# A change to a kernel

A Trainium2 kernel in raw Bass. Each change is traced through the code before it is run; then its result is given, and at the end why.

## The inputs

From the reference program:

~~~python
D_MODEL = 1024
BATCH = 1
SEQ = 256
DEPTH = 1
GRID_W = 64
CTX_LEN = 256
D_MIX = D_MODEL
CONV_CH = D_MIX // 2
CONV_WIDTH = 31
N_HEADS = 8
HEAD_DIM = (D_MIX - CONV_CH) // N_HEADS
ATTN_W = N_HEADS * HEAD_DIM
NA_ROWS = 8
NA_COLS = 16
QB_W = 16
KB_W = 32
N_EXPERTS = 16
D_EXPERT = 2048
EC_FACTOR = 2
N_MOD = 6
EPS = 1e-6
NEG_INF = -1e30
W_IN_COLS = 2 * CONV_CH + 3 * ATTN_W
DEPTH_2 = 2
CHUNK = 64
Q_BLOCK = 128
N_A_LAYERS = DEPTH_2 // 2
N_B_LAYERS = DEPTH_2 - N_A_LAYERS
NEG = -1e30
A_HEADS = 16
A_HEAD_DIM = D_MODEL // A_HEADS
IDX_HEADS = 8
IDX_DIM = 64
TOPK_MAX = 256
A_IN_COLS = A_HEADS * A_HEAD_DIM + 2 * A_HEAD_DIM + IDX_HEADS * IDX_DIM + IDX_DIM + IDX_HEADS
N_BUCKETS = 32
MAX_DISTANCE = 128
B_HEADS = 16
QK_NOPE = 64
QK_ROPE = 32
QK_DIM = QK_NOPE + QK_ROPE
V_DIM = 64
KV_LORA = 256
Q_LORA = 384
ROPE_THETA = 10000.0
D_FF = 4 * D_MODEL
_drawn_inputs = setup_inputs
def setup_inputs(seed=0):
    out = dict(first_inputs(seed))
    for name, value in second_inputs(seed + 1).items():
        if name != "x":
            out[name + "_2"] = value
    return out
def setup_inputs(seed=0):
    import zlib
    import numpy as np
    out = dict(_drawn_inputs(seed))
    spreads = {}
    factors = {'norm_mix_g': 3.491,
     'conv_b': 2.843,
     'conv_ln_g': 3.9,
     'conv_ln_b': 3.824,
     'rpb': 5.154,
     'norm_ffn_g': 2.805,
     'a_q_norm_2': 8.0,
     'a_k_norm_2': 8.0,
     'kv_norm_2': 8.0,
     'kv_lora_norm_2': 8.0,
     'k_norm_2': 8.0,
     'b_attn_norm_2': 8.0,
     'b_q_lora_norm_2': 8.0,
     'b_q_norm_2': 8.0}
    for name, (base, spread) in spreads.items():
        noise = np.random.default_rng([zlib.crc32(name.encode()), seed]).standard_normal(out[name].shape)
        drawn = base * np.exp(spread * noise) if base else spread * noise
        out[name] = jnp.asarray(drawn.astype(out[name].dtype))
    for name, factor in factors.items():
        out[name] = (out[name] * factor).astype(out[name].dtype)
    return out
~~~

## The kernel

This version passes the check below. Parts that the changes do not touch are left out, as marked.

~~~python
from contextlib import ExitStack
import numpy as np
import concourse.bass as bass
from concourse import mybir
F32 = mybir.dt.float32
F32R = mybir.dt.float32r
ALU = mybir.AluOpType
ACT = mybir.ActivationFunctionType
AX = mybir.AxisListType.X
P = 128
T = 256
NT = T // P
D = 1024
KD = D // P
# ... lines 15 to 17 left out
GRID_W = 64
# ... lines 19 to 22 left out
NA_ROWS, NA_COLS = 8, 16
HD = 64
RPB_R, RPB_C = 2 * NA_ROWS - 1, 2 * NA_COLS - 1
L_CTX = 256
N_EXP = 16
# ... lines 28 to 35 left out
N_BUCKETS = 32
REL = 2 * T - 1
QK_NOPE, QK_ROPE, QK_DIM = 64, 32, 96
# ... lines 39 to 41 left out
SLOT = 4096
# ... lines 43 to 48 left out
V_C, V_CC, V_MIX, V_FFN, V_A, V_KV, V_B, V_MLP = 0, 8, 16, 24, 32, 40, 48, 56
V_CB, V_LG, V_LB, V_KVL, V_QL, V_AQ, V_AK, V_KN, V_QN, V_END = 72, 76, 80, 84, 86, 89, 90, 91, 92, 93
# ... lines 51 to 72 left out
def bucket_rows():
    half, exact = N_BUCKETS // 2, N_BUCKETS // 4
# ... lines 75 to 80 left out
class Banks:
    def __init__(self, full, free, chunk_used):
        self.full, self.free, self.chunk_used = full, free, chunk_used
        self.fills, self.signals, self.at, self.last, self.marks = [0] * 8, [0] * 8, {}, 7, {}
    def add(self, name, chunk=None, among=range(8)):
# ... lines 86 to 88 left out
        self.last = b
# ... lines 90 to 96 left out
    def filled(self, name):
        b, _, n, chunk = self.at[name]
        return (self.full[b], n) if chunk is None else (self.chunk_used, chunk + 1)
# ... lines 100 to 107 left out
    def wait_all_free(self, eng, mark, among=range(8)):
        for b, n in enumerate(self.marks[mark]):
            if n and b in among:
# ... lines 111 to 113 left out
        self.eng, self.sem, self.n, self.turn = eng, sem, 0, 0
# ... lines 115 to 122 left out
def two_blocks(nc, I, out, rel_scratch):
    ctx = ExitStack()
    with ctx:
# ... lines 126 to 128 left out
        def sem(name):
            if name not in sems:
                sems[name] = ctx.enter_context(nc.semaphore(name))
            return sems[name]
        REGIONS = {"ring": [SLOTS, SLOT], "xn": [NT, D], "feat": [4096], "big": [6144], "mid": [4096], "low": [4096],
# ... lines 134 to 138 left out
        x = sb("x", [P, NT, D])
        brow = sb("brow", [P, 3, 512])
        vT = sb("vT", [P, V_END])
# ... lines 142 to 144 left out
        A1 = sb("A1", [P, 2, KD])
        A2 = sb("A2", [P, KD])
        B2 = sb("B2", [P, KD])
        wr = sb("wr", [P, KD, N_EXP])
        kn_bc = sb("kn_bc", [P, QK_ROPE])
        qn_bc = sb("qn_bc", [P, QK_ROPE])
# ... lines 151 to 167 left out
        ctxt = cut(low, 0, NT, D)
# ... lines 169 to 171 left out
        g1bc, g2y = cut(low, 0, D), low[:, 1024:1536]
# ... lines 173 to 188 left out
        G, Gw, gfin = cut(big, 0, NT, 512), cut(big, 1024, NT, 512), cut(big, 2048, D)
# ... lines 190 to 207 left out
        ckr, dq = cut(xnf, 0, NT, KV_LORA + QK_ROPE), cut(xnf, 576, NT, Q_LORA)
# ... lines 209 to 211 left out
        q_squares, k_squares = cut(browf, 0, NT, HEADS // 2, QK_DIM), cut(prob, 0, NT * HEADS, QK_NOPE)
# ... lines 213 to 218 left out
        w_mod, w_in, w_out = I["w_mod"][0], I["w_in"][0], I["w_out"][0]
        chunks = []
        def chunk(src):
            chunks.append(src)
            return len(chunks) - 1
        def mod_chunk(r, kp):
            return chunk(w_mod[2 * P * kp:2 * P * (kp + 1), 2048 * r:2048 * (r + 1)].rearrange("(k p) n -> p k n", p=P))
        mods = {(0, kp): mod_chunk(0, kp) for kp in range(4)}
# ... lines 227 to 234 stand in the diff
        chunks += [None] * (PER_EXP * N_EXP)
        FIRST_SPLIT = len(chunks)
        A_CUTS = [(1024, 1536), (1536, A_COLS), (0, 512), (512, 1024)]
        pa_c = [chunk(cols(I["a_w_in_2"][0], a, b)) for a, b in A_CUTS]
        wo2 = [chunk(cols(I["a_w_o_2"][0], 512 * n, 512 * (n + 1))) for n in range(2)]
        first_mlp = [len(chunks)]
        chunks += [None] * (2 * N_FC)
        dkv_c, dq_c = chunk(cols(I["w_dkv_2"], 0, KV_LORA + QK_ROPE)), chunk(cols(I["b_w_dq_2"][0], 0, Q_LORA))
        ukv_c = chunk(cols(I["w_ukv_2"], 0, HEADS * 2 * HD))
        uq_c = [chunk(cols(I["b_w_uq_2"][0], 768 * n, 768 * (n + 1))) for n in range(2)]
        wo3 = [chunk(cols(I["b_w_o_2"][0], 512 * n, 512 * (n + 1))) for n in range(2)]
# ... lines 246 to 249 left out
        def mlp_src(layer, c, down):
            if down:
                return I["mlp_w_down_2"][layer, bass.ds(c * FC, FC), :].rearrange("(k p) n -> p k n", p=P)
            return I["mlp_w_up_2"][layer, :, bass.ds(c * FC, FC)].rearrange("(k p) n -> p k n", p=P)
        early_split = list(proj.values())
# ... lines 255 to 261 left out
        def high_slot(n):
            return EARLY + early_split.index(n) % 2 if n < FIRST_EXP else (slot(n) + RAW) % SLOTS
        def loads(n):
            return slot_full[slot(n)], 16 * sum(1 for m in range(n + 1) if slot(m) == slot(n))
        def last_user(n, s):
            return max([m + 1 for m in range(n) if slot(m) == s or m in early_split and high_slot(m) == s], default=0)
        def split_no(n):
            return early_split.index(n) if n < FIRST_EXP else len(early_split) + n - FIRST_SPLIT
        def held(n, k):
            return ring[:, slot(n), :].rearrange("p (k n) -> p k n", k=k)
        def held_as(n, src):
            k, w = src.shape[1], src.shape[2]
            return ring[:, slot(n), 0:k * w].rearrange("p (k n) -> p k n", k=k)
        def loaded(n, width):
            return ring[:, slot(n), 0:width]
        def high(n, width):
            return ring_r[:, high_slot(n), 0:width]
        def low_part(n, width):
            return ring_r[:, slot(n), 0:width]
        def split_as(n, k, width):
            return tuple(v(n, k * width).rearrange("p (k n) -> p k n", k=k) for v in (high, low_part))
        def width_of(n):
            return SLOT if chunks[n] is None else chunks[n].shape[1] * chunks[n].shape[2]
        slot_full = [sem(f"slot_full{s}") for s in range(SLOTS)]
        chunk_used = sem("chunk_used")
        banks = Banks([sem(f"bank_full{b}") for b in range(8)], [sem(f"bank_free{b}") for b in range(8)], chunk_used)
        def group(*names, chunk=None, among=range(8)):
            for i, name in enumerate(names):
                banks.add(name, chunk if i == len(names) - 1 else None, among)
# ... lines 291 to 307 stand in the diff
        N_AT = 16
        MODS_AT = (2, 5, 8, 11)
        def attention_groups(pre, n, among=range(8)):
            group(f"{pre}S0", f"{pre}S1", among=among)
            for i in range(n + 1):
                if i + 2 < n:
                    group(f"{pre}S{i + 2}", among=among)
                if i < n:
                    group(f"{pre}T{i}", among=among)
                if i:
                    group(f"{pre}O{i - 1}", among=among)
        group("mod2", among=[7], chunk=mods[2, 3])
        attention_groups("na", N_AT, unmodded)
        group("modT2", "bc2", "bc3")
        def out_groups(name, cs):
            for n in range(2):
                group(f"{name}0{n}")
            for n in range(2):
                group(f"{name}1{n}", chunk=cs[n])
        out_groups("wo", wo1)
        banks.mark("sums")
        group(*(f"x2T{i}" for i in range(4)), "lg", "affT", "mkT", "pos", among=range(4))
        banks.mark("experts")
        group(*(f"hT{i}" for i in range(4)), among=range(6))
        for i in range(2):
            group(f"pa{i}0", f"pa{i}1", chunk=pa_c[i])
        group("qiT0", "qiT1", "wi", "kkT", "ix0", "ix1", "ix2", "ix3", "ix4", "ix5")
        for i in range(2, 4):
            group(f"pa{i}0", f"pa{i}1", chunk=pa_c[i])
        group(*(f"q2T{i}" for i in range(4)))
        attention_groups("sa", N_AT)
        out_groups("ao", wo2)
        group(*(f"m0T{i}" for i in range(4)))
        banks.mark("mlp0")
        group(*(f"bT{i}" for i in range(4)), among=range(6))
        group("ckr0", "ckr1", chunk=dkv_c)
        group("dq0", "dq1", chunk=dq_c)
        group("ckvT")
        group(*(f"ukv{t}{n}" for t in range(NT) for n in range(4)), chunk=ukv_c)
        group("dqT0", "dqT1")
        for n in range(2):
            group(*(f"uq{t}{2 * n + m}" for t in range(NT) for m in range(2)), chunk=uq_c[n])
        group(*(f"k3T{i}" for i in range(8)), *(f"q3T{i}" for i in range(8)))
        attention_groups("la", N_AT)
        out_groups("bo", wo3)
        group(*(f"m1T{i}" for i in range(4)))
# ... lines 354 to 359 left out
        def sparse_heads(i):
            first = 4 * (i % 8 // 2) + i % 2
            return slice(first, first + 3, 2)
        in_parts = [f"{g}{i}" for g, n in (("hT", 4), ("m0T", 4), ("bT", 4), ("bTq", 4)) for i in range(n)]
        in_parts += ["ckvT", "dqT0", "dqT1"] + [f"m1T{i}" for i in range(4)]
        def hi_out(name):
            return sem("hi_out"), in_parts.index(name) + 1
# ... lines 367 to 384 left out
        def drained(name):
            b, n, _, _ = banks.at[name]
            return banks.free[b], n + 1
        def bk(name):
            return bank[banks.bank(name)]
        GATE, UP, MISC, TURN = bank[0], bank[1], bank[2], bank[3]
        SUM = bank[4:8]
        def mvec(m, who, k):
            n = 2 * m + k // 4
            return modT[:, n // 4, k % 4, n % 4, who:who + 1]
        norms = {n: tuple(stat(NT) for _ in range(3)) for n in ("rx", "rc", "r2", "rf", "ra", "rm0", "rb", "rm1", "rkv", "rq", "rkr")}
# ... lines 396 to 403 left out
        kr, kr2 = (stat(NT * QK_ROPE).rearrange("p (t c) -> p t c", t=NT) for _ in range(2))
        block = ctx.enter_context(nc.Block())
        @block.sync
        def _(sp):
            def stream(n, src, reuse=0, turn=0):
                if last_user(n, slot(n)):
                    sp.wait_ge(chunk_used, last_user(n, slot(n)) + turn)
                sp.dma_start(held_as(n, src), src).then_inc(slot_full[slot(n)], 16)
            sp.dma_start(con[:, :], I["constants"]).then_inc(sem("ld_con"), 16)
            sp.dma_start(x[:, :, :], I["x"][0].rearrange("(t p) d -> p t d", p=P)).then_inc(sem("ld_x"), 16)
            for n in range(proj["a"] + 1):
                stream(n, chunks[n])
            sp.dma_start(ctxt, I["ctx"][0].rearrange("(t p) d -> p t d", p=P)).then_inc(sem("ld_ctx"), 16)
            for n in range(proj["a"] + 1, FIRST_EXP):
                stream(n, chunks[n])
            def expert_src(e, i):
                if i < 8:
                    w = I["w_gate" if i < 4 else "w_up"][0, e, 2 * P * (i % 4):2 * P * (i % 4 + 1), :]
                else:
                    w = I["w_down"][0, e, 4 * P * (i - 8):4 * P * (i - 7), :]
# ... lines 424 to 448 left out
        def _(pool):
            pool.memset(brow[:, 0:2, :], 0.0).then_inc(sem("brow_zero"), 1)
            pool.memset(brow2, 0.0).then_inc(sem("brow_zero"), 1)
            for v, g in ((V_KN, I["k_norm_2"].rearrange("(a d) -> a d", a=1)), (V_QN, I["b_q_norm_2"])):
                pool.dma_start(v_rows[v:v + 1, 0:QK_DIM], g).then_inc(sem("ld_gains"), 16)
                pool.dma_start(v_rows[v:v + 1, QK_DIM:P], g[:, 0:P - QK_DIM]).then_inc(sem("ld_gains"), 16)
            def weights_low(n):
                width = width_of(n)
                pool.wait_ge(sem("w_high"), split_no(n) + 1)
                pool.tensor_tensor(low_part(n, width), loaded(n, width), high(n, width).bitcast(F32), ALU.subtract)\
                    .then_inc(sem("w_low_in"), 1)
            rpb = I["rpb"]
            def bias_rows(qr):
                for h in range(NA_HEADS):
                    p0 = GRID_W * (1 - qr % 2)
                    src = bass.AP(rpb.tensor, (h * RPB_R + NA_ROWS - 1 - qr) * RPB_C + NA_COLS - GRID_W,
# ... lines 465 to 471 stand in the diff
            pool.wait_ge(sem("x1"), 1)
            gf = I["norm_final_g"].rearrange("(a d) -> a d", a=1)
            pool.dma_start(gfin, gf.to_broadcast([P, D])).then_inc(sem("ld_gfin"), 16)
            pool.wait_ge(sem("xf"), NT)
            pool.wait_ge(sem("rel_saved"), 16)
            pool.dma_start(strips, bass.AP(rel_scratch.tensor, 0, [[1, P], [REL, HEADS], [1, 384]]))\
                .then_inc(sem("ld_strips"), 16)
            pool.wait_ge(sem("ld_strips"), 16)
            for t in range(NT):
# ... lines 481 to 483 left out
                pool.tensor_tensor(b, strips[:, :, P * (1 - t):P * (1 - t) + n],
                                   selm[:, t, 0:n].unsqueeze(1).to_broadcast([P, HEADS, n]), ALU.add).then_inc(sem("sa_bias"), 1)
# ... lines 486 to 488 left out
        def _(act):
            link = Link(act, sem("act_order"))
            def rows(v, src, r):
                act.dma_start(v_rows[v:v + r, :], src.rearrange("(r c) -> r c", c=P)).then_inc(sem("ld_rows"), 16)
            for v, c in ((V_C, I["c"][0]), (V_CC, I["c_ctx"])):
                act.dma_start(v_rows[v:v + 8, :], c.rearrange("(r c) -> r c", c=P)).then_inc(sem("ld_c"), 16)
            rows(V_MIX, I["norm_mix_g"][0], 8)
            rows(V_FFN, I["norm_ffn_g"][0], 8)
            rows(V_A, I["a_attn_norm_2"][0], 8)
            rows(V_KV, I["kv_norm_2"], 8)
            rows(V_B, I["b_attn_norm_2"][0], 8)
            rows(V_MLP, I["mlp_norm_2"].rearrange("l d -> (l d)"), 16)
            rows(V_CB, I["conv_b"][0], 4)
            rows(V_LG, I["conv_ln_g"][0], 4)
            rows(V_LB, I["conv_ln_b"][0], 4)
            rows(V_KVL, I["kv_lora_norm_2"], 2)
            rows(V_QL, I["b_q_lora_norm_2"][0], 3)
            for v, name in ((V_AQ, "a_q_norm_2"), (V_AK, "a_k_norm_2")):
                for half in range(2):
                    act.dma_start(v_rows[v:v + 1, HD * half:HD * (half + 1)], I[name]).then_inc(sem("ld_rows"), 16)
            act.dma_start(onehot[0:N_BUCKETS, :], I["bucket_rows"]).then_inc(sem("ld_rel"), 16)
            act.dma_start(rel_tab[0:N_BUCKETS, :], I["rel_bias_2"]).then_inc(sem("ld_rel"), 16)
            act.dma_start(cw_rows[0:TAPS, :], I["conv_w"][0]).then_inc(sem("ld_cw"), 16)
            act.wait_ge(sem("brow_zero"), 2)
            b_mod = I["b_mod"][0].rearrange("(r j c) -> j r c", r=3, j=4)
# ... lines 514 to 522 stand in the diff
                ss, rs, _ = norms[name]
                for t in range(NT):
                    for w in ready(t) if ready else ():
                        act.wait_ge(*w)
                    link(act.activation(junk[:, t, 0:width], src[:, t, 0:width], ACT.Square, accum_out=ss[:, t:t + 1]))
                    act.activation(rs[:, t:t + 1], ss[:, t:t + 1], ACT.Sqrt, bias=eps, scale=1.0 / width)\
                        .then_inc(sem(name + "_root"), 1)
            def residual_done(name):
# ... lines 531 to 533 left out
            act.activation(sc[:, :, 0:2].rearrange("p k w -> p w k"),
                           vT[:, 0:2 * KD].rearrange("p (w k) -> p w k", w=2), ACT.Silu).then_inc(sem("silu_c"), 1)
            act.wait_ge(sem("eps"), 1)
            act.wait_ge(sem("ld_x"), 16)
            rms("rx", x, xn, D)
            act.wait_ge(*drained("rel"))
            act.dma_start(rel_scratch, rel_rows[0:HEADS, :]).then_inc(sem("rel_saved"), 16)
            def weights_high(n, b=0):
                width = width_of(n)
                full, count = loads(n)
                act.wait_ge(full, b * (16 * 6 // RAW) + count)
                if last_user(n, high_slot(n)):
                    act.wait_ge(chunk_used, b * 6 + last_user(n, high_slot(n)))
                act.activation(high(n, width), loaded(n, width), ACT.Copy).then_inc(sem("w_high"), 1)
            def inputs_high(who, name):
                for i in range(4):
                    act.wait_ge(*banks.filled(f"{name}{i}"))
                    if who:
                        act.wait_ge(*banks.filled("cT3"))
                    for k in (2 * i, 2 * i + 1):
# ... lines 554 to 568 stand in the diff
                               ACT.Sigmoid).then_inc(banks.drain_sem(f"g{i}"), 1)
            weights_high(proj["k"])
            for i in range(2):
                act.wait_ge(*banks.filled(f"q{i}"))
                act.activation(qT1[:, 2 * i:2 * i + 2, :].rearrange("p a (t b) -> p (a t) b", t=NT)[:, :, ::-1],
                               bk(f"q{i}")[:, :].rearrange("p (a b) -> p a b", a=4), ACT.Copy, scale=HD ** -0.5).then_inc(banks.drain_sem(f"q{i}"), 1)
            weights_high(proj["v"])
            act.wait_ge(sem("rel_saved"), 16)
            for dst, name, order in ((kT1, "k", range(4)), (v1, "v", V_ORDER)):
                for i in order:
# ... lines 579 to 581 left out
                    act.activation(dst[:, i, :], bk(f"{name}{i}")[:, :], ACT.Copy)\
# ... lines 583 to 586 left out
            for i in range(2):
                act.wait_ge(*banks.filled(f"yT{i}"))
                for m in (2 * i, 2 * i + 1):
                    last = act.activation(mixT[:, m, :], bk(f"yT{i}")[:, (m % 2) * T:(m % 2 + 1) * T], ACT.Silu,
                                          bias=vT[:, V_LB + m:V_LB + m + 1], scale=vT[:, V_LG + m:V_LG + m + 1])
                last.then_inc(banks.drain_sem(f"yT{i}"), 1)
            def attend(pre, step, out, signal):
# ... lines 594 to 600 left out
                def output(i):
                    dst, src = out(i)
                    act.wait_ge(*banks.filled(f"{pre}O{i}"))
                    act.activation(dst, src, ACT.Copy).then_inc(signal(i), 1)
                exp(0)
                for i in range(N_AT):
# ... lines 607 to 611 left out
                    act.activation(pT[i % 4][:, 0:n, :], bk(f"{pre}T{i}")[:, 0:n * P].rearrange("p (a b) -> p a b", a=n),
                                   ACT.Copy).then_inc(banks.drain_sem(f"{pre}T{i}"), 1)
# ... lines 614 to 617 left out
            def parts_high(name, dst, n=4, v=None):
                for i in range(n):
                    act.wait_ge(*banks.filled(f"{name}{i}"))
                    if v is None:
                        last = act.activation(dst[0][:, 2 * i:2 * i + 2, :],
                                              bk(f"{name}{i}")[:, :].rearrange("p (a b) -> p a b", a=2), ACT.Copy)
                    else:
                        for k in (2 * i, 2 * i + 1):
                            last = act.activation(dst[0][:, k, :], bk(f"{name}{i}")[:, (k % 2) * T:(k % 2 + 1) * T], ACT.Copy,
                                                  scale=vT[:, v + k:v + k + 1])
                    last.then_inc(sem("hi_out"), 1)
            def mlp_units(layer):
                n0 = 2 * N_FC * layer
                def units(c, turn=0):
                    for half in range(2):
                        if half == 0:
# ... lines 634 to 636 left out
                        if n0 + 2 * c + half >= 2:
                            act.wait_ge(sem("ml_unit"), 2 * turn + (n0 + 2 * c + half - 1))
                        act.activation(relu_sb[half], bank[half][:, :], ACT.Relu).then_inc(sem("ml_relu"), 1)
                weights_high(first_mlp[layer] + 1)
                weights_high(first_mlp[layer] + 2)
                units(0)
                weights_high(first_mlp[layer] + 3)
                units(1)
                with act.Fori(0, (N_FC - 2) // 3) as b:
                    for i in range(3):
                        n = mlp_chunk(layer, 2 + i, False)
                        weights_high(n + 1, b)
                        weights_high(n + 2, b)
                        units(2 + i, 3 * b)
            warm_root()
            rms("r2", x, xn, D, lambda t: [(sem("x1"), t + 1)])
# ... lines 653 to 668 left out
            for t in range(NT):
                act.wait_ge(sem("rf_ss"), t + 1)
                act.activation(rs[:, t:t + 1], ss[:, t:t + 1], ACT.Sqrt, bias=eps, scale=1.0 / D).then_inc(sem("rf_root"), 1)
            weights_high(pa_c[0])
            rms("ra", x, xn, D, lambda t: [(sem("xf"), t + 1)])
            weights_high(pa_c[1])
            parts_high("hT", hA2, v=V_A)
            weights_high(pa_c[2])
            def project_out(i):
                a, b = A_CUTS[i]
                act.wait_ge(*banks.filled(f"pa{i}1"))
                act.activation(pa[:, 1, a:b], bk(f"pa{i}1")[:, 0:b - a], ACT.Copy).then_inc(banks.drain_sem(f"pa{i}1"), 1)
# ... lines 681 to 708 left out
            rms("rb", x, xn, D, lambda t: [(sem("xm0"), t + 1)])
# ... lines 710 to 732 left out
            weights_high(uq_c[0])
            latents_high("ckvT", ckvT, V_KVL, 0, 2)
            rms("rq", dq, cut(prob, 512, NT, Q_LORA), Q_LORA, lambda t: [drained(f"dq{t}")])
            weights_high(uq_c[1])
            for n in range(4):
                act.wait_ge(*banks.filled(f"ukv1{n}"))
                act.activation(kv[:, 1, 4 * n:4 * n + 4, :], bk(f"ukv1{n}")[:, :].rearrange("p (a b) -> p a b", a=4),
                               ACT.Copy).then_inc(banks.drain_sem(f"ukv1{n}"), 1)
# ... lines 741 to 743 left out
            for half in range(2):
                if half:
                    act.wait_ge(sem("q3_ss"), half)
                for t in range(NT):
                    for m in range(2):
                        g, h = f"uq{t}{2 * half + m}", 8 * half + 4 * m
                        src = bk(g)[:, 0:4 * QK_DIM].rearrange("p (a b) -> p a b", a=4)
                        act.wait_ge(*banks.filled(g))
                        act.activation(Q3[:, t, h:h + 4, :], src, ACT.Copy)
                        act.activation(q_squares[:, t, 4 * m:4 * m + 4, :], src, ACT.Square).then_inc(banks.drain_sem(g), 1)
                head_rms("q3", HEADS, 1.0 / QK_DIM, half + 1)
                weights_high(wo3[half])
            act.wait_ge(sem("qk_gain"), 1)
            def heads_out(name, dst, v, pairs):
                for i in pairs:
                    act.wait_ge(*banks.filled(f"{name}{i}"))
                    act.activation(dst[0:QK_DIM, 2 * i:2 * i + 2, :],
                                   bk(f"{name}{i}")[0:QK_DIM, :].rearrange("p (a b) -> p a b", a=2), ACT.Copy,
                                   scale=vT[0:QK_DIM, v:v + 1]).then_inc(banks.drain_sem(f"{name}{i}"), 1)
            heads_out("k3T", kT3, V_KN, range(8))
            heads_out("q3T", qT3, V_QN, range(4))
            weights_high(first_mlp[1])
            attend("la", pair_step, lambda i: la_out(i, 0), lambda i: sem("la_hi"))
            warm_root()
            rms("rm1", x, xn, D, residual_done("bo"))
# ... lines 769 to 771 left out
        def _(pe):
            def need(n, turn=0):
                full, count = loads(n)
# ... lines 775 to 779 left out
            def turn_tokens(src, name, n=4, order=ident, ready=None):
                for t in range(NT):
                    if ready:
                        pe.wait_ge(sem(ready), t + 1)
                    for i in range(n):
                        if t == 0:
                            banks.wait_free(pe, f"{name}{i}")
                        for k in (2 * i, 2 * i + 1):
                            c = (k % 2) * T + t * P
                            last = pe.transpose(bk(f"{name}{i}")[:, c:c + P], src[:, t, k * P:(k + 1) * P], order)
                        if t == NT - 1:
                            end(last, f"{name}{i}")
# ... lines 792 to 797 left out
            def need_split(n, turn=0):
                if n < FIRST_EXP:
                    pe.wait_ge(sem("w_low_in"), split_no(n) + 1)
# ... lines 801 to 818 left out
            end(pe.transpose(bk("vT")[:, 0:V_END], v_rows[0:V_END, :], ident[0:V_END, 0:V_END]), "vT")
            def mod_products(r, kp):
                n = mods[r, kp]
                need(n)
                if kp == 0:
                    banks.wait_free(pe, f"mod{r}")
                for kk in range(2):
                    k = 2 * kp + kk
                    for j in range(4):
                        last = pe.matmul(bk(f"mod{r}")[32 * j:32 * j + 32, :], sc[:, k, :],
                                         held(n, 2)[:, kk, 512 * j:512 * j + 512], start=(k == 0), stop=(k == KD - 1))
                used(last)
# ... lines 831 to 837 left out
            for kp in range(3):
                mod_products(0, kp)
            pe.wait_ge(sem("ld_rel"), 32)
            last = pe.matmul(bk("rel")[0:HEADS, 0:REL], rel_tab[0:N_BUCKETS, :], onehot[0:N_BUCKETS, :], start=True, stop=True)
            end(last, "rel")
            pe.wait_ge(sem("ld_cw"), 16)
            for m in range(4):
                last = pe.transpose(bk("cw")[:, m * P:m * P + TAPS], cw_rows[0:TAPS, m * P:(m + 1) * P],
                                    ident[0:TAPS, 0:TAPS])
            end(last, "cw")
# ... lines 848 to 854 stand in the diff
                tiles = [(m, h) for m in range(4) for h in inputs]
                for i, (m, h) in enumerate(tiles):
                    g = f"{name}{i // 2}"
                    if i % 2 == 0:
                        banks.wait_free(pe, g)
                    for k in range(KD):
                        last = split_product(bk(g)[:, (i % 2) * T:(i % 2 + 1) * T],
# ... lines 862 to 864 left out
                        end(last, g)
            for name in "agqkv":
                if name == "k":
                    pe.wait_ge(*drained("cT3"))
                if name != "v":
                    feature_major(name, proj[name], hx if name == "k" else hx[0:1])
                else:
# ... lines 872 to 885 stand in the diff
            pe.wait_ge(sem("conv_tap"), 4 * TAPS)
            for t in range(NT):
                banks.wait_free(pe, f"yc{t}")
                for m in range(4):
                    last = pe.transpose(bk(f"yc{t}")[:, m * P:(m + 1) * P], acc[:, m, t * P:(t + 1) * P], ident)
                end(last, f"yc{t}")
            pe.wait_ge(*drained("yc0"))
            pe.wait_ge(*drained("yc1"))
            turn_tokens(ytm, "yT", 2)
# ... lines 895 to 931 left out
            def na_between(i):
                if i in MODS_AT:
                    mod_products(2, MODS_AT.index(i))
# ... lines 935 to 945 left out
            turn_tokens(xn, "x2T", ready="r2_xn")
# ... lines 947 to 952 left out
            pe.wait_ge(sem("ld_wr"), 16)
            banks.wait_free(pe, "lg")
            for t in range(NT):
                for k in range(KD):
                    last = pe.matmul(bk("lg")[:, t * N_EXP:(t + 1) * N_EXP], hA[:, k, t * P:(t + 1) * P], wr[:, k, :],
# ... lines 958 to 1133 left out
            def turn_latents(name, k0, nk, src):
                banks.wait_free(pe, name)
                for k in range(nk):
                    for t in range(NT):
                        last = pe.transpose(bk(name)[:, k * T + t * P:k * T + (t + 1) * P],
                                            src[:, t, (k0 + k) * P:(k0 + k + 1) * P], ident)
# ... lines 1140 to 1158 left out
            for name, src, ready in (("k3T", K3, "k3"), ("q3T", Q3, "q3")):
                for i in range(8):
                    pe.wait_ge(sem(ready), 1 + (name == "q3T" and i >= 4))
                    banks.wait_free(pe, f"{name}{i}")
                    for j in range(2):
                        for t in range(NT):
                            c = j * T + t * P
                            last = pe.transpose(bk(f"{name}{i}")[0:QK_DIM, c:c + P], src[:, t, 2 * i + j, :], ident)
# ... lines 1167 to 1183 left out
            turn_tokens(xn, "m1T", ready="rm1_xn")
# ... lines 1185 to 1188 left out
        def _(dve):
# ... lines 1190 to 1192 left out
            def normed(name, dst, src, width, t):
                _, rs, rr = norms[name]
                dve.wait_ge(sem(name + "_root"), t + 1)
                link(dve.reciprocal(rr[:, t:t + 1], rs[:, t:t + 1]))
                return dve.tensor_scalar(dst[:, t, 0:width], src[:, t, 0:width], rr[:, t:t + 1], None, ALU.mult)
            def lo_part(dst, k, src, v):
                return dve.scalar_tensor_tensor(out=dst[1][:, k, :], in0=src, scalar=vT[:, v + k:v + k + 1],
                                                in1=dst[0][:, k, :].bitcast(F32), op0=ALU.mult, op1=ALU.subtract)
            def parts_low(name, dst, n=4, v=None):
                for i in range(n):
                    dve.wait_ge(*hi_out(f"{name}{i}"))
                    if v is None:
                        last = dve.tensor_tensor(dst[1][:, 2 * i:2 * i + 2, :], split(bk(f"{name}{i}")[:, :], 2),
                                                 dst[0][:, 2 * i:2 * i + 2, :].bitcast(F32), ALU.subtract)
                    else:
                        for k in (2 * i, 2 * i + 1):
                            last = lo_part(dst, k, bk(f"{name}{i}")[:, (k % 2) * T:(k % 2 + 1) * T], v)
                    last.then_inc(banks.drain_sem(f"{name}{i}"), 1)
            def plain(name, dst, n):
                for i in range(n):
                    dve.wait_ge(*banks.filled(f"{name}{i}"))
                    dve.tensor_copy(dst[:, 2 * i:2 * i + 2, :], split(bk(f"{name}{i}")[:, :], 2))\
                        .then_inc(banks.drain_sem(f"{name}{i}"), 1)
            def weights_low(n, turn=0, part=0, of=1):
                width = width_of(n)
                cs = slice(width * part // of, width * (part + 1) // of)
                if part == 0:
                    dve.wait_ge(sem("w_high"), split_no(n) + 1 + turn)
                last = dve.tensor_tensor(low_part(n, width)[:, cs], loaded(n, width)[:, cs], high(n, width)[:, cs].bitcast(F32),
                                         ALU.subtract)
# ... lines 1223 to 1228 left out
            dve.tensor_copy(vT[:, 0:V_MIX], bk("cvec")[:, 0:V_MIX]).then_inc(banks.drain_sem("cvec"), 1)
            dve.wait_ge(*banks.filled("vT"))
            dve.tensor_copy(vT[:, V_MIX:], bk("vT")[:, V_MIX:V_END]).then_inc(banks.drain_sem("vT"), 1)
            dve.wait_ge(*drained("vT"))
            link(dve.memset(vT[QK_NOPE:QK_DIM, V_KN:V_QN + 1], 1.0))
            dve.tensor_scalar(vT[0:QK_DIM, V_QN:V_QN + 1], vT[0:QK_DIM, V_QN:V_QN + 1], QK_DIM ** -0.5, None, ALU.mult)\
                .then_inc(sem("qk_gain"), 1)
            for t in range(NT):
                normed("rx", xn, x, D, t).then_inc(sem("rx_xn"), 1)
            def mod_row(r):
                dve.wait_ge(*banks.filled(f"mod{r}"))
                dve.wait_ge(sem("ld_brow"), 64)
                dve.tensor_tensor(modrow[r], bk(f"mod{r}")[:, :], bias_row[r], ALU.add)\
                    .then_inc(banks.drain_sem(f"mod{r}"), 1)
            def mod_columns(r):
                dve.wait_ge(*banks.filled(f"modT{r}"))
                src = bk(f"modT{r}")[:, :].rearrange("p (c j g) -> p c j g", c=4, j=4)[:, :, :, 0:2]
                dve.tensor_copy(modT[:, r, :, :, :], src).then_inc(banks.drain_sem(f"modT{r}"), 1)
            def scale_vector(dst, m, who, v):
                for j in range(2):
                    n = 2 * m + j
                    last = dve.scalar_tensor_tensor(out=dst[:, 4 * j:4 * j + 4], in0=modT[:, n // 4, :, n % 4, who], scalar=1.0,
                                                    in1=vT[:, v + 4 * j:v + 4 * j + 4], op0=ALU.add, op1=ALU.mult)
                return last
            dve.wait_ge(*banks.filled("rel"))
            dve.tensor_copy(rel_rows[0:HEADS, :], bk("rel")[0:HEADS, 0:REL]).then_inc(banks.drain_sem("rel"), 1)
# ... lines 1255 to 1265 stand in the diff
                    h = bk(f"{name}{i}")
                    for k in (2 * i, 2 * i + 1):
                        cs = slice((k % 2) * T, (k % 2 + 1) * T)
                        last = dve.tensor_scalar(h[:, cs], h[:, cs], A1[:, who, k:k + 1], mvec(0, who, k), ALU.mult, ALU.add)
                    link(last)
# ... lines 1271 to 1289 stand in the diff
                def tap(b, j, out):
                    m = 2 * i + b
                    dve.wait_ge(sem("conv_tap"), n0 + 2 * j + (b - 1))
                    dve.scalar_tensor_tensor(out=out, in0=vpad[:, m, bass.ds(j, T)], scalar=cw[:, m, bass.ds(j, 1)],
                                             in1=run[b], op0=ALU.mult, op1=ALU.add).then_inc(sem("conv_tap"), 1)
                for b in range(2):
                    m = 2 * i + b
                    dve.tensor_scalar(run[b], vpad[:, m, 0:T], cw[:, m, 0:1], vT[:, V_CB + m:V_CB + m + 1],
                                      ALU.mult, ALU.add).then_inc(sem("conv_tap"), 1)
                with dve.Fori(1, TAPS - 1) as j:
                    for b in range(2):
# ... lines 1301 to 1306 stand in the diff
            mod_columns(1)
            def broadcast_row(i):
                dve.wait_ge(*banks.filled(f"bc{i}"))
                rows = slice(0, P) if i < 2 else slice(64 * (i - 2), 64 * (i - 1))
                dst = g1bc[:, 512 * i:512 * (i + 1)] if i < 2 else g2y[rows, :]
                dve.tensor_copy(dst, bk(f"bc{i}")[rows, :]).then_inc(banks.drain_sem(f"bc{i}"), 1)
            broadcast_row(0)
# ... lines 1314 to 1323 left out
            for t in range(NT):
                dve.tensor_scalar(ytm[:, t, :], bk(f"yc{t}")[:, :], ln_mv[:, 2 * t:2 * t + 1], ln_r[:, t:t + 1],
                                  ALU.subtract, ALU.mult).then_inc(banks.drain_sem(f"yc{t}"), 1)
            dve.wait_ge(sem("ld_bias"), 16 * NA_HEADS * T // GRID_W)
            for t in range(NT):
                v = bias[:, t, :, :].rearrange("p h (r c) -> p (h r) c", c=GRID_W)
                last = dve.tensor_tensor(v, v, colmask.unsqueeze(1).to_broadcast([P, 32, GRID_W]), ALU.add)
            link(last)
            def attend(pre, step, add_biases, out=None, between=None):
# ... lines 1333 to 1347 left out
                def low_outputs(i):
                    dve.wait_ge(sem(pre + "_hi"), i + 1)
                    hi, src = out(i, 0)
                    dve.tensor_tensor(out(i, 1)[0], src, hi.bitcast(F32), ALU.subtract).then_inc(banks.drain_sem(f"{pre}O{i}"), 1)
# ... lines 1352 to 1363 left out
            def na_bias(i, s):
                link(dve.tensor_tensor(s[:, 0, 0:T], s[:, 0, 0:T], bias[:, i // 8, i % 8, :], ALU.add))
# ... lines 1366 to 1372 left out
            scale_vector(A2[:, :], 4, 0, V_FFN)
            for j in range(2):
                n = 6 + j
                last = dve.tensor_copy(B2[:, 4 * j:4 * j + 4], modT[:, n // 4, :, n % 4, 0])
            link(last)
            for t in range(NT):
                for n in range(2):
# ... lines 1380 to 1384 left out
                    last = dve.tensor_tensor(xs, xs, tmp, ALU.add)
                    if n == 0:
                        link(last)
                    else:
                        last.then_inc(sem("x1"), 1)
                        dve.wait_ge(sem("x1"), t + 1)
                        normed("r2", xn, x, D, t).then_inc(sem("r2_xn"), 1)
            for i in range(4):
                dve.wait_ge(*banks.filled(f"x2T{i}"))
                for k in (2 * i, 2 * i + 1):
                    last = dve.tensor_scalar(hA[:, k, :], bk(f"x2T{i}")[:, (k % 2) * T:(k % 2 + 1) * T],
                                             A2[:, k:k + 1], B2[:, k:k + 1], ALU.mult, ALU.add)
# ... lines 1397 to 1401 left out
            dve.tensor_tensor(aff, aff, lg_r.unsqueeze(2).to_broadcast([P, NT, N_EXP]), ALU.mult).then_inc(sem("aff"), 1)
            def take_largest(values, rest, m8, n):
                src = values
                for _ in range(n // 8):
                    link(dve.max(m8, src))
                    link(dve.match_replace(rest, m8, src, TAKEN))
                    src = rest
# ... lines 1409 to 1419 left out
            link(dve.scalar_tensor_tensor(out=posm, in0=posm, scalar=-1.0, in1=mk, op0=ALU.add, op1=ALU.add))
            for t in range(NT):
                g3 = split(G[:, t, :], N_EXP)
                link(dve.tensor_tensor(g3, iota.unsqueeze(1).to_broadcast([P, N_EXP, CAP]),
# ... lines 1424 to 1449 left out
            for t in range(NT):
                dve.wait_ge(sem("rf_halves"), t + 1)
                dve.tensor_tensor(ss[:, t:t + 1], half_ss[:, t, 0:1], half_ss[:, t, 1:2], ALU.add).then_inc(sem("rf_ss"), 1)
            dve.wait_ge(sem("ld_gfin"), 16)
            for t in range(NT):
                dve.wait_ge(sem("rf_root"), t + 1)
                link(dve.reciprocal(rr[:, t:t + 1], rs[:, t:t + 1]))
                for d in range(2):
                    cs = slice(512 * d, 512 * d + 512)
# ... lines 1459 to 1461 left out
            for t in range(NT):
                normed("ra", xn, x, D, t).then_inc(sem("ra_xn"), 1)
# ... lines 1464 to 1473 left out
            def head_norm(at, heads, count):
# ... lines 1475 to 1478 left out
                dve.tensor_reduce(hs[0][:, 0:n], split(squares, n), AX, ALU.add).then_inc(sem("qk_ss"), 1)
# ... lines 1480 to 1539 left out
            def residual(name, norm):
                for t in range(NT):
                    for n in range(2):
# ... lines 1543 to 1546 left out
                        if n == 1:
                            for m in range(2):
                                dve.wait_ge(*drained(f"{name}{t}{m}"))
                            normed(norm, xn, x, D, t).then_inc(sem(norm + "_xn"), 1)
            def mlp(layer, done, norm=None):
                parts_low(f"m{layer}T", hA2, v=V_MLP + KD * layer)
                def units(c, blocks=0):
                    for half in range(2):
                        dve.wait_ge(sem("ml_relu"), 2 * blocks + (2 * N_FC * layer + 2 * c + half + 1))
# ... lines 1556 to 1559 left out
                        dve.tensor_tensor(lo, r, hi.bitcast(F32), ALU.subtract).then_inc(sem("ml_unit"), 1)
# ... lines 1561 to 1578 left out
                for t in range(NT):
# ... lines 1580 to 1587 left out
                    if norm:
                        dve.wait_ge(sem(done), t + 1)
                        normed(norm, xn, x, D, t).then_inc(sem(norm + "_xn"), 1)
# ... lines 1591 to 1600 left out
            def latents_out(name, dst, width):
                for t in range(NT):
                    dve.wait_ge(*banks.filled(f"{name}{t}"))
                    dve.tensor_copy(dst[:, t, :], bk(f"{name}{t}")[:, 0:width]).then_inc(banks.drain_sem(f"{name}{t}"), 1)
# ... lines 1605 to 1624 left out
            dve.wait_ge(sem("ld_kn"), 32)
            half = QK_ROPE // 2
# ... lines 1627 to 1663 left out
            for part in range(2):
# ... lines 1665 to 1683 left out
                dve.tensor_tensor(qr, qr, rot, ALU.add).then_inc(sem("q3"), 1)
# ... lines 1685 to 1720 left out
~~~

## The check

Each version is built for the chip and then run in the instruction-level simulator with its race detector on. The run must end, and the outputs must be finite and agree with the reference within bounds. A version can fail by a data race, a semaphore race, a deadlock, NaN or inf, wrong values, a read of memory that it has not written, or a refusal by the build. The simulator fills memory that was never written with NaN and refuses most reads of bytes that still belong to an earlier tile. The race detector takes semaphore waits and drains, with what follows from them, as order. Queue order serves between TensorE's matmuls and transposes, except in the row-tile case below; on another engine it does not order a compute instruction's write after an earlier compute instruction's read, whatever the distance. It also counts as data races, when nothing orders them, two engines on one PSUM bank and 32-partition quadrant, reads included; two matmuls from different row tiles of one tiling mode into one bank and quadrant; and two Pool instructions in which different Q7 cores both read or both write the same 16 partitions, the cores being counted from each operand's start partition. A wait on an engine's compute instruction covers its earlier compute instructions. Most reads of SBUF or PSUM bytes last written under another tensor's name are refused, padding included.

## Change 1, to the kernel above

~~~diff
--- before.py
+++ after.py
@@ -227,8 +227,10 @@
         proj = {}
         for i, name in enumerate("agqkv"):
             proj[name] = chunk(cols(w_in, 512 * i, 512 * (i + 1)))
-        for m in range(8):
-            mods[1 + m // 4, m % 4] = mod_chunk(1 + m // 4, m % 4)
+            if i:
+                mods[1, i - 1] = mod_chunk(1, i - 1)
+        for kp in range(4):
+            mods[2, kp] = mod_chunk(2, kp)
         wo1 = [chunk(cols(w_out, 512 * n, 512 * (n + 1))) for n in range(2)]
         FIRST_EXP = len(chunks)
         PER_EXP = 12
@@ -291,17 +293,17 @@
         group("cvec", "vT")
         group("mod0", chunk=mods[0, 3])
         group("rel", "cw", *(f"xT{i}" for i in range(4)), "modT0")
-        group(*(f"cT{i}" for i in range(4)), among=range(4, 8))
         CONV = (bank[4], bank[5])
         lower = range(4)
         group("a0", "a1", chunk=proj["a"], among=lower)
+        group(*(f"cT{i}" for i in range(4)), among=range(4, 8))
         group("g0", among=lower)
         group("g1", chunk=proj["g"], among=lower)
+        group("mod1", among=[6], chunk=mods[1, 3])
         group("q0", "q1", chunk=proj["q"], among=lower)
         group("k0", "k1", "k2", "k3", chunk=proj["k"], among=lower)
         V_ORDER = (2, 3, 0, 1)
         group(*(f"v{i}" for i in V_ORDER), chunk=proj["v"], among=lower)
-        group("mod1", among=[6], chunk=mods[1, 3])
         group("modT1", "bc0", "bc1", among=lower)
         unmodded = range(7)
         group("yc0", "yc1", "yT0", "yT1", among=unmodded)
@@ -465,7 +467,13 @@
                                   [[1, GRID_W], [RPB_C, T // GRID_W], [1, GRID_W]])
                     dst = bias[p0:p0 + GRID_W, qr // 2, h, :].rearrange("p (r c) -> p r c", c=GRID_W)
                     pool.dma_start(dst, src).then_inc(sem("ld_bias"), 16)
-            for name in "agqkv":
+            for half in range(2):
+                cs = slice(SLOT // 2 * half, SLOT // 2 * (half + 1))
+                pool.wait_ge(sem("w_high" if half else "a_high"), 1)
+                last = pool.tensor_tensor(low_part(proj["a"], SLOT)[:, cs], loaded(proj["a"], SLOT)[:, cs],
+                                          high(proj["a"], SLOT)[:, cs].bitcast(F32), ALU.subtract)
+            last.then_inc(sem("w_low_in"), 1)
+            for name in "gqkv":
                 weights_low(proj[name])
             for qr in range(4):
                 bias_rows(qr)
@@ -514,9 +522,6 @@
             for who in range(2):
                 act.dma_start(brow[who:who + 97:32, 0:2, :], b_mod[:, 0:2, :]).then_inc(sem("ld_brow"), 16)
                 act.dma_start(brow2[who:who + 97:32, :], b_mod[:, 2, :]).then_inc(sem("ld_brow"), 16)
-            act.dma_start(wr[:, :, :], I["w_router"][0].rearrange("(k p) e -> p k e", p=P)).then_inc(sem("ld_wr"), 16)
-            for dst, src in ((kn_bc, I["k_norm_2"].rearrange("(a d) -> a d", a=1)), (qn_bc, I["b_q_norm_2"])):
-                act.dma_start(dst[:, :], src[:, QK_NOPE:].to_broadcast([P, QK_ROPE])).then_inc(sem("ld_kn"), 16)
             def warm_root():
                 link(act.activation(warm, eps, ACT.Sqrt))
             def rms(name, src, junk, width, ready=None):
@@ -554,15 +559,23 @@
                         last = act.activation(hx[who][0][:, k, :], bk(f"{name}{i}")[:, (k % 2) * T:(k % 2 + 1) * T], ACT.Identity,
                                               bias=mvec(0, who, k), scale=A1[:, who, k:k + 1])
                     last.then_inc(sem("hx_hi"), 1)
-            weights_high(proj["a"])
-            act.wait_ge(sem("A1"), 1)
+            act.wait_ge(*loads(proj["a"]))
+            for half in range(2):
+                cs = slice(SLOT // 2 * half, SLOT // 2 * (half + 1))
+                act.activation(high(proj["a"], SLOT)[:, cs], loaded(proj["a"], SLOT)[:, cs], ACT.Copy)\
+                    .then_inc(sem("w_high" if half else "a_high"), 1)
+            act.wait_ge(sem("A1"), 4)
+            act.wait_ge(*drained("modT0"))
             inputs_high(0, "xT")
             act.wait_ge(sem("ld_ctx"), 16)
             act.wait_ge(sem("pad_zero"), 1)
             rms("rc", ctxt, cut(big, 0, NT, D), D)
             weights_high(proj["g"])
+            act.dma_start(wr[:, :, :], I["w_router"][0].rearrange("(k p) e -> p k e", p=P)).then_inc(sem("ld_wr"), 16)
+            for dst, src in ((kn_bc, I["k_norm_2"].rearrange("(a d) -> a d", a=1)), (qn_bc, I["b_q_norm_2"])):
+                act.dma_start(dst[:, :], src[:, QK_NOPE:].to_broadcast([P, QK_ROPE])).then_inc(sem("ld_kn"), 16)
+            weights_high(proj["q"])
             inputs_high(1, "cT")
-            weights_high(proj["q"])
             for i in range(2):
                 act.wait_ge(*banks.filled(f"g{i}"))
                 act.activation(sg[:, 2 * i:2 * i + 2, :], bk(f"g{i}")[:, :].rearrange("p (a b) -> p a b", a=2),
@@ -848,7 +861,6 @@
             turn_tokens(xn, "xT", ready="rx_xn")
             mod_products(0, 3)
             mod_turn(0)
-            turn_tokens(ctxt, "cT", ready="rc_xn")
             pe.wait_ge(*drained("xT3"))
             def feature_major(name, n, inputs):
                 need_split(n)
@@ -872,14 +884,16 @@
                     need_split(proj["v"])
                     for i in V_ORDER:
                         token_major_split(f"v{i}", hx[i // 2], split_as(proj["v"], KD, 512), (i % 2) * P, 512)
+                if name == "a":
+                    turn_tokens(ctxt, "cT", ready="rc_xn")
+                else:
+                    mod_products(1, "gqkv".index(name))
             def mod_broadcast(i):
                 n = (4, 5, 10, 11)[i]
                 j = n % 4
                 banks.wait_free(pe, f"bc{i}")
                 end(pe.matmul(bk(f"bc{i}")[:, :], ones[32 * j:32 * j + 1, :], modrow[n // 4][32 * j:32 * j + 1, :],
                               start=True, stop=True), f"bc{i}")
-            for kp in range(4):
-                mod_products(1, kp)
             mod_turn(1)
             mod_broadcast(0)
             mod_broadcast(1)
@@ -1255,11 +1269,16 @@
             dve.wait_ge(*banks.filled("cw"))
             dve.tensor_copy(cw[:, :, :], split(bk("cw")[:, :], 4)[:, :, 0:TAPS]).then_inc(banks.drain_sem("cw"), 1)
             mod_row(0)
+            dve.wait_ge(*banks.filled("modT0"))
+            turned = bk("modT0")[:, :].rearrange("p (c j g) -> p c j g", c=4, j=4)
+            for who in range(2):
+                for j in range(2):
+                    dve.scalar_tensor_tensor(out=A1[:, who, 4 * j:4 * j + 4], in0=turned[:, :, 2 + j, who], scalar=1.0,
+                                             in1=vT[:, V_MIX + 4 * j:V_MIX + 4 * j + 4], op0=ALU.add, op1=ALU.mult)\
+                        .then_inc(sem("A1"), 1)
+            dve.wait_ge(sem("A1"), 4)
             mod_columns(0)
             dve.wait_ge(*drained("modT0"))
-            scale_vector(A1[:, 0, :], 1, 0, V_MIX)
-            link(scale_vector(A1[:, 1, :], 1, 1, V_MIX))
-            dve.tensor_copy(B2[:, :], A1[:, 0, :]).then_inc(sem("A1"), 1)
             for who, name in enumerate(("xT", "cT")):
                 for i in range(4):
                     dve.wait_ge(sem("hx_hi"), 4 * who + i + 1)
@@ -1271,19 +1290,20 @@
                     dve.tensor_tensor(hx[who][1][:, 2 * i:2 * i + 2, :], split(h[:, :], 2),
                                       hx[who][0][:, 2 * i:2 * i + 2, :].bitcast(F32), ALU.subtract)\
                         .then_inc(banks.drain_sem(f"{name}{i}"), 1)
-                    if who == 0 and i == 2:
-                        for t in range(NT):
-                            normed("rc", ctxt, ctxt, D, t).then_inc(sem("rc_xn"), 1)
+                if who == 0:
+                    for t in range(NT):
+                        normed("rc", ctxt, ctxt, D, t).then_inc(sem("rc_xn"), 1)
             dve.wait_ge(sem("pad_zero"), 1)
             dve.wait_ge(*drained("cw"))
             dve.wait_ge(*drained("vT"))
             for name in ("cT0", "cT1"):
                 dve.wait_ge(*drained(name))
-            def conv(i):
+            def gated(i):
                 dve.wait_ge(*banks.filled(f"a{i}"))
                 dve.wait_ge(*drained(f"g{i}"))
                 dve.tensor_tensor(vpad[:, 2 * i:2 * i + 2, PAD:PAD + T], split(bk(f"a{i}")[:, :], 2),
                                   sg[:, 2 * i:2 * i + 2, :], ALU.mult).then_inc(banks.drain_sem(f"a{i}"), 1)
+            def conv(i):
                 dve.wait_ge(*drained(f"a{i}"))
                 n0 = 2 * TAPS * i
                 run = [CONV[i][:, T * b:T * (b + 1)] for b in range(2)]
@@ -1301,6 +1321,8 @@
                         tap(b, j, run[b])
                 for b in range(2):
                     tap(b, TAPS - 1, acc[:, 2 * i + b, :])
+            gated(0)
+            gated(1)
             conv(0)
             conv(1)
             mod_row(1)
~~~

### Trace

1. Hunks in order.
 - Chunk table: mods[1,*] interleave with g, q, k, v; the mods[2,*] numbers are rebuilt.
 - Group table: the cT group moves after a0, a1; mod1 (bank 6) moves ahead of q.
 - Pool: low part of chunk a in two column halves, on new semaphore `a_high` and on `w_high`.
 - Act, early: the wr, kn_bc and qn_bc loads leave the prologue.
 - Act, later: high part of a in halves; A1 wait becomes 4 plus `drained("modT0")`; the loads land after `weights_high(proj["g"])`; `weights_high(proj["q"])` precedes `inputs_high(1, "cT")`.
 - PE: the ctxt transposes move after a; `mod_products(1, ..)` goes after g, q, k, v.
 - DVE: A1 is computed straight from PSUM, the B2 copy is dropped, rc normalisation follows all four xT parts, `gated` is split from `conv`.

2. Chunk numbers. mods[0] are 0..3, a=4, g=5, mods[1,0]=6, q=7, mods[1,1]=8, k=9, mods[1,2]=10, v=11, mods[1,3]=12, mods[2]=13..16, wo1=17,18. FIRST_EXP stays 19. PE order is a; g, then `"gqkv".index("g")`=0 giving chunk 6; q 7, mod 8; k 9, mod 10; v 11, mod 12. Each `used` therefore arrives in number order, which `chunk_used` thresholds need. `stream` issues 0..4, ctx, then 5..18, the same order.

3. Bank numbers. The body of `add` is left out; `self.last = 7` and `self.last = b` suggest rotation. On that reading: cvec 0, vT 1, mod0 2, rel 3, cw 4, xT0..3 5,6,7,0, modT0 1, a0 2, a1 3, cT0..3 4,5,6,7, g0 0, g1 1, mod1 6, q0 0, q1 1, k 2,3,0,1, V_ORDER 2,3,0,1, modT1 2, bc0 3, bc1 0, yc0 1, yc1 2, yT0 3, yT1 4, mod2 7. PE opens groups in this same order, so per-bank fill counts match. The fixed CONV banks 4,5 are still those of cT0 and cT1, whose drains DVE awaits.

4. Does mod1 in bank 6 collide with anything through its long accumulation? `banks.wait_free` waits at kp 0 for cT2. Act's read of cT2 comes before `hx_hi`, on which DVE waits before its in-place write and drain. Later groups use 0..3, and conv uses 4,5. `start=(k == 0)` touches bank 6 only, one start per column quadrant. `mod_row(1)` waits for mod1 filled, chunk_used 13. No other group enters bank 6 between. Closed.

5. Can the new order deadlock? PE finishes a, so chunk_used=5, then waits for `rc_xn`. Act has by then done high a, xT and rms rc, so `rc_root` is available. DVE needs hx_hi 4 and `rc_root`; neither needs cT. Act's `weights_high(q)` writes the high slot of index 2, shared with a, and needs chunk_used 5, already reached before the cT transposes. Its load of chunk 7 depends on `slot`, left out; a reuse distance of 3 or more satisfies it, and the EARLY + 0/1 layout points to slots below EARLY for raw chunks. Next, g needs its low part from Pool, whose high part precedes Act's `weights_high(q)` and `inputs_high(1, "cT")`.

6. Continue: mod (1,0) waits for cT2 drained, which needs Act `inputs_high(1)`, which needs cT3 filled, issued before g. Fine. q0 in bank 0 waits for g0, drained by Act's Sigmoid after cT high. Act's `weights_high(k)` needs g used (6). k0 in bank 2 and k1 in bank 3 need a0 and a1 drained. DVE drains both in `gated(0)`, `gated(1)` before either conv, awaiting g0 and g1. k2, k3 need q0, q1, drained by Act before `weights_high(v)`, which awaits chunk_used 8 (q), satisfied. v follows k drains. No cycle appears.

7. Halves of a. width_of(a) = 8*512 = 4096 = SLOT, so the halves are 0:2048 and 2048:4096. Act increments a_high for the first and w_high for the second; Pool waits a_high 1, then w_high 1. w_high is 1 after a, 2 after g, so `split_no(g)+1`=2 still holds. w_low_in is incremented once, on the second half. Does it cover the first? A wait on an engine's compute instruction covers its earlier compute instructions under the check. The Trainium skill warns that Pool cores do not wait for each other, but both operations keep each core on its own partitions and disjoint columns, and PE waits for the latter completion. The omitted high-slot wait is `last_user(4, EARLY)`: with raw chunks 0..3 below EARLY it is 0, so nothing is lost. The slot rule itself is left out.

8. A1. `turned[:, :, 2 + j, who]` has c=4 columns, the same entries that `mod_columns` copies and that `scale_vector(.., 1, who, ..)` read (n = 2+j). One tensor input is in PSUM, the other in SBUF, which is legal. vT columns 16..23 were written before `dve.wait_ge(*drained("vT"))`. Four increments match both waits of 4. Act also reads modT through `mvec`; is that covered now that A1 no longer follows modT? `act.wait_ge(*drained("modT0"))` closes it, and DVE retains its own wait.

9. Could g1 overwrite bank 1 while A1 is being formed? g1 awaits modT0's drain, posted by `mod_columns(0)` after `dve.wait_ge(sem("A1"), 4)`, so both uses are complete. Dropped `B2 = A1`: both halves of B2 are later written from modT before the hA step reads them.

10. ctxt. DVE writes it in place after `rc_root` t+1, which follows Act's Square read of that t. PE waits for rc_xn t+1. `inputs_high` with who=1 waits for cT3 filled before writing hx[1], so any overlay there on ctxt is guarded. The later g1bc overwrite of the same low region sits behind cT drains. k still waits for `drained("cT3")`.

11. gated/conv. vpad waits for `pad_zero`; each a drain is posted by its product, and `conv(i)` waits for it before reading vpad. The conv_tap total is 4*31=124, and n0=0 then 62, unchanged. yT1 on bank 4 is written after PE waited for 124 taps. yT0 in bank 3 needs bc0, drained in `broadcast_row(0)`; yc1 in bank 2 needs modT1, drained just before; yc0 in bank 1 needs v1 from Act. naS0 in bank 0 needs bc1; its drain stands in left-out lines, ahead of attention by the pattern.

12. Moved loads: wr, kn_bc, qn_bc are separate tensors. PE awaits ld_wr 16 and DVE ld_kn 32 much later; no early printed reader loses data. Same queue, same totals.

13. Weighing: no certain fault. The riskiest new access is DVE's PSUM read for A1 beside Act's use of modT, closed by the A1 count of 4 and `drained("modT0")`. Remaining doubt is in the unseen `slot` and `add` bodies. The forecast is a pass.

Verdict before the run: it passes the check (chance of passing: 85 in 100).

### Result

The version passed the check. It also gave the right result on a Trainium2 chip.

## Why change 1 passed

A near version deadlocked:

~~~text
DeadlockException: Deadlock detected!
simulate(): machine quiescent with 6 timeline(s) still parked — deadlock:
  Core 0: ACT waits for PE, PE waits for PL, PL waits for ACT.
  The program has branches, so an instruction said to be still to come may never run.
  Core 0: ACT is stuck at I-561 (EventSemaphore, just before kernel.py:595): bank_full2 (Sem109) is 2 and must be >= 3. PE I-2075 (Matmult, kernel.py:819) would add 1, but comes 24 instructions after I-2051, where PE is stuck; 33 more instructions would add to it.
[cut]
~~~

From that version to this one:

~~~diff
--- before.py
+++ after.py
@@ -470,5 +470,5 @@
             for half in range(2):
                 cs = slice(SLOT // 2 * half, SLOT // 2 * (half + 1))
-                pool.wait_ge(sem("a_high"), half + 1)
+                pool.wait_ge(sem("w_high" if half else "a_high"), 1)
                 last = pool.tensor_tensor(low_part(proj["a"], SLOT)[:, cs], loaded(proj["a"], SLOT)[:, cs],
                                           high(proj["a"], SLOT)[:, cs].bitcast(F32), ALU.subtract)
@@ -563,6 +563,6 @@
             for half in range(2):
                 cs = slice(SLOT // 2 * half, SLOT // 2 * (half + 1))
-                last = act.activation(high(proj["a"], SLOT)[:, cs], loaded(proj["a"], SLOT)[:, cs], ACT.Copy)\
-                    .then_inc(sem("a_high"), 1)
+                act.activation(high(proj["a"], SLOT)[:, cs], loaded(proj["a"], SLOT)[:, cs], ACT.Copy)\
+                    .then_inc(sem("w_high" if half else "a_high"), 1)
             act.wait_ge(sem("A1"), 4)
             act.wait_ge(*drained("modT0"))
~~~

The easiest place to break is the count on `w_high`. Chunk a no longer goes through `weights_high`, yet later Pool steps still wait for `split_no(n) + 1`: 2 for g, 3 for q, 4 for k, 5 for v. `.then_inc(sem("w_high" if half else "a_high"), 1)` keeps a's one increment, so v's own high copy makes 5. Pool's waits for a use the same two semaphores.

The near version put both increments on `a_high`. `w_high` was then one short: g made 1, q 2, k 3, v 4. Pool's low parts of g, q and k could still proceed, each one high copy late. The low part of v needed 5, and Act's next high copy comes after it has read the k and v groups. Hence the message's cycle: ACT waits for PE (`bank_full2` 2, needs 3), PE waits for PL at I-2051, PL waits for ACT. The message does not name the group, but the counts point to the first v group, since k's low part needs only 4. The deciding rule is the code's wait arithmetic; the cycle is the message's.

The trace in hindsight. Step 7 decided it: "w_high is 1 after a, 2 after g, so `split_no(g)+1`=2 still holds", which extends to 5 for v. Step 6 did not trace Pool's low parts of q, k and v, though the near run stuck in that chain.

Step 3's bank map rested on the left-out body of `add`. Its "k 2,3,0,1, V_ORDER 2,3,0,1", with mod0 and a0 also in bank 2, makes the first v group that bank's fourth fill. That agrees with the message's wait for 3: by `filled`, a group that carries a chunk, such as mod0, is awaited on `chunk_used`, so the signals on `bank_full2` are those of a0, k0 and v2.

Steps 5, 7 and 11 also leaned on left-out lines. The result settles the doubts over `slot`, `add` and bc1's drain for this program.

To carry over. When one chunk's step is written out by hand in place of a shared helper, recount every semaphore whose later waits use a running index, through to the last chunk before the producer itself waits on the consumer.
